# Hybrid encoder layers with forget, latent and cross attention, convolution, feed-forward

A Trainium2 kernel in Tile, and a series of changes to it. Each change is traced through the code, then its result is given.

For each layer, `run` calls `mixers` (forget-gated attention, convolution, latent attention), then `merge`, an output projection, `cross`, another projection and `ffn`. Most products use F32R high and low parts prepared by `split`, `split_scaled` or `apply_h`; TensorE accumulates in PSUM banks with the tags `d`, `S`, `T`, `o` and `n`, VectorE and ScalarE evacuate them, and with GpSimd they normalise and add. In layer 0, `begin` runs the preparatory steps that the letters of `ORDER` name, among them `cached_latents` and `memory`, which leave their results in the DRAM tiles `kc_scr`, `vc_scr`, `mk_scr` and `mv_scr`. The layers' norms collect eight squares per half with `sumsq8`, sum them over partitions in `mean_eps`, and spread the reciprocal root over all partitions with a diagonal and a matmul of ones. The scheduler derives semaphore waits from the recorded accesses of tiles, and each tag's `bufs` limits how many of its tiles are live.

## The kernel

This version passes the check below. Parts that the changes do not touch are left out, as marked.

~~~python
from contextlib import ExitStack
import numpy as np
import concourse.bass as bass
import concourse.tile as tile
from concourse import mybir
from concourse._compat import with_exitstack
F32 = mybir.dt.float32
F32R = mybir.dt.float32r
BF16 = mybir.dt.bfloat16
AF = mybir.ActivationFunctionType
ALU = mybir.AluOpType
AX = mybir.AxisListType
PSUM = bass.MemoryType.PSUM
DRAM = bass.MemoryType.DRAM
P = 128
NP_, NS = 512, 64
NT = NP_ + NS
HALF = ((0, 288), (288, 576))
EPS = 1e-6
DM = 1024
DFF = 2816
NMEM = 256
MLA_SCALE = (64 + 32) ** -0.5
CA_SCALE = 128 ** -0.5
SKEW = 4
CONV_AT = {11: (0,), -1: (1,), 0: (2,), 2: (3,)}
ORDER = "xwh0ltcbnLmM"
GEARLY, FEARLY = 3, 2
RAW, WH = 3, 10
LAT_AT, MEM_AT = (1,), ((0, 1), (), ())
STAGES, NACT = ((0, 4), (4, 9), (9, 14), (14, 18), (18, 22)), 14
APOOL, XPOOL, OPOOL = (0, 1, 2, 3), (0, 1, 2, 3, 4), (0, 1, 2, 3, 4)
DENSE, ATTN = ("d", "d", "S", "S"), ("d", "d", "n")
G_N, G_Q, G_KV, G_MEM, CW, BF, SC, FW, SF = 0, 48, 51, 53, 61, 73, 74, 90, 222
NPAR = 398
FQ, FK, CQ, CKV, CX, CC, CB, GATE, MIX, CAQ, UP, MK, NW8 = 0, 4, 8, 11, 13, 17, 21, 25, 49, 57, 61, 105, 109
class Weights:
    def __init__(self, pieces):
        self.pieces = pieces
    def cols(self, c, n):
        hi, lo = self.pieces[c // 512]
        o = c % 512
        return hi[:, o:o + n], lo[:, o:o + n]
class Kernel:
    def __init__(self, ctx, tc, I, O, L):
# ... lines 46 to 48 left out
        self.const = e(tc.tile_pool(name="const", bufs=1))
        self.raw = e(tc.tile_pool(name="raw", bufs=RAW))
        self.wp = e(tc.tile_pool(name="wp", bufs=WH))
        self.hp = e(tc.tile_pool(name="hp", bufs=16))
        self.xp = e(tc.tile_pool(name="xp", bufs=8))
        self.rp = e(tc.tile_pool(name="rp", bufs=1))
        self.sm = e(tc.tile_pool(name="sm", bufs=4))
        self.dram = e(tc.tile_pool(name="scr", bufs=1, space=DRAM))
        self.psum = e(tc.tile_pool(name="psum", bufs=1, space=PSUM))
        self.dtags, self.dcount = DENSE, 0
        c = self.const
        self.ident = c.tile([P, 128], F32, name="ident")
        self.cos = c.tile([P, NT], F32, name="cos")
        self.sin = c.tile([P, NT], F32, name="sin")
        self.ones = c.tile([P, 128], F32, name="ones")
        nc.vector.memset(self.ones, 1.0)
        self.negh = c.tile([P, 4], F32, name="negh")
        nc.vector.memset(self.negh, -0.5)
        self.identb = c.tile([P, 128], BF16, name="identb")
        self.masks = c.tile([P, 192], BF16, name="masks")
        self.bsel = c.tile([P, 259], F32R, name="bsel")
        self.bcol = c.tile([P, 10], F32, name="bcol")
        self.causal = self.masks[:, 0:128]
        self.causal2 = self.masks[:, 128:192]
        self.x_scr = self.dram.tile([8, P, NT], F32, name="x_scr")
        self.mk_scr = [self.dram.tile([4, P, NMEM], F32, name=f"mk_scr{l}") for l in range(L)]
        self.mv_scr = [self.dram.tile([2, P, 512], F32, name=f"mv_scr{l}") for l in range(L)]
        self.o_scr = [[self.dram.tile([4, P, NT], F32, name=f"o_scr{l}{k}") for k in range(3)] for l in range(L)]
        self.rm_scr = self.dram.tile([P, NMEM + 2], F32, name="rm_scr")
        self.kr_scr = [self.dram.tile([32, NT], F32, name=f"kr_scr{l}") for l in range(L)]
        self.kc_scr = [self.dram.tile([4, 2, P, 512], F32, name=f"kc_scr{l}") for l in range(L)]
        self.vc_scr = [self.dram.tile([4, P, 4, 256], F32, name=f"vc_scr{l}") for l in range(L)]
    def load_consts(self):
# ... lines 82 to 84 left out
        mraw = self.raw.tile([P, 1024], F32, tag="raw", name="mraw")
# ... lines 86 to 90 left out
    def bank(self, tag, shape=(P, 512)):
        return self.psum.tile(list(shape), F32, tag=tag, name="ps_" + tag, bufs={"d": 2, "S": 2, "T": 2, "o": 1, "n": 1}[tag])
    def dbank(self):
        self.dcount += 1
        return self.bank(self.dtags[self.dcount % len(self.dtags)])
    def act(self, out, in_, scale=1.0, func=AF.Copy, **k):
        self.nc.scalar.activation(out, in_, func, scale=scale, **k)
    def sub(self, out, a, b):
        self.nc.vector.tensor_tensor(out, a, b, op=ALU.subtract)
    def split(self, hi, lo, src):
        self.act(hi, src)
        self.sub(lo, src, hi.bitcast(F32))
    def split_scaled(self, hi, lo, src, scale):
        self.act(hi, src, scale=scale)
        self.nc.vector.scalar_tensor_tensor(lo, src, scale, hi.bitcast(F32), op0=ALU.mult, op1=ALU.subtract)
    def load_w(self, ap, cols):
        pieces = []
        for c0 in range(0, cols, 1024):
            n0 = min(1024, cols - c0)
            raw = self.raw.tile([P, 1024], F32, tag="raw", name="raw")
            self.nc.sync.dma_start(raw[:, :n0], ap[:, c0:c0 + n0])
            for c in range(0, n0, 512):
                n = min(512, n0 - c)
                hi = self.wp.tile([P, 512], F32R, tag="wh", name="wh")
                lo = self.wp.tile([P, 512], F32R, tag="wl", name="wl")
# ... lines 116 to 123 left out
    def dense_half(self, W, c0, M, acts, a, b):
        ps = self.dbank()
        out = ps[:M, :b - a]
        KT = len(acts)
        for kt in range(KT):
            hi, lo = acts[kt]
            K = hi.shape[0]
            wh, wl = W.cols(c0 + kt * M, M)
            self.mm3(out, (wh[:K], wl[:K]), (hi[:, a:b], lo[:, a:b]), kt == 0, kt == KT - 1)
        return out
    def tok_major(self, acts, t0, n, W, c0, N):
        ps = self.dbank()
        out = ps[:n, :N]
        KT = len(acts)
# ... lines 138 to 141 left out
    def w8(self, l, t):
        return self.load_w(self.I["w8"][l, t], 1024)
    def par(self, c, n=1):
        return self.prm[:, c:c + n] if c < FW else self.fprm[:, c - FW:c - FW + n]
    def rstd(self, acc, n, dim, pool):
        nc = self.nc
        c = 96 if n % 96 == 0 else 128
        ns = n // c
        ps = self.bank("n", [P, 512])
        for j in range(ns):
            nc.tensor.matmul(ps[:c, j:j + 1], acc[:, j * c:(j + 1) * c], self.ones[:, 0:1], start=True, stop=True)
        s = self.sm.tile([P, 4], F32, tag="s", name="s")
        nc.vector.tensor_scalar(s[:c, :ns], ps[:c, :ns], 1.0 / dim, EPS, op0=ALU.mult, op1=ALU.add)
        r = self.sm.tile([P, 4], F32, tag="r", name="r")
        nc.gpsimd.tensor_tensor(r[:c, :ns], s[:c, :ns], self.negh[:c, :ns], op=ALU.pow)
        d = pool.tile([P, 288], F32, tag="nd", name="nd", bufs=1)
        nc.vector.tensor_tensor(
            d[:c, :n].rearrange("p (j c) -> p j c", c=c),
            self.ident[:c, None, :c].to_broadcast([c, ns, c]),
            r[:c, :ns, None].to_broadcast([c, ns, c]),
            op=ALU.mult,
        )
        R = self.bank("n", [P, 512])
        nc.tensor.matmul(R[:, :n], self.ones[:c, :], d[:c, :n], start=True, stop=True)
        return R[:, :n]
    def sumsq_add(self, acc, ap, first, n, pool, eng=None):
        if first:
            self.act(acc, ap, func=AF.Square)
        else:
            q = pool.tile([P, 288], F32, tag="sq", name="sq", bufs=self.nsq)
            self.act(q[:, :n], ap, func=AF.Square)
            (eng or self.nc.vector).tensor_tensor(acc, acc, q[:, :n], op=ALU.add)
    def sums(self, pool, tag, n=2, bufs=4):
        return [pool.tile([P, 288], F32, tag=tag, name=tag, bufs=bufs) for _ in range(n)]
    def square(self, out, ap):
        self.act(out, ap, func=AF.Square)
    def square_pool(self, out, ap):
        self.nc.gpsimd.tensor_tensor(out, ap, ap, op=ALU.mult)
    def sumsq8(self, accs, ap, kt, pool, np_, square=None):
        square = square or self.square
        on_pool = kt in np_
        k = int(on_pool)
        if kt == 7:
            q = pool.tile([P, 288], F32, tag="sq", name="sq", bufs=self.nsq)
            square(q, ap)
            accs.append(q)
        elif kt == (np_[0] if on_pool else min(set(range(8)) - set(np_))):
            square(accs[k], ap)
        else:
            q = pool.tile([P, 288], F32, tag="sq", name="sq", bufs=self.nsq)
            square(q, ap)
            (self.nc.gpsimd if on_pool else self.nc.vector).tensor_tensor(accs[k], accs[k], q, op=ALU.add)
    def new_h(self):
        return [(self.hp.tile([P, NT], F32R, tag="h", name="hh"), self.hp.tile([P, NT], F32R, tag="h", name="hl"))
                for _ in range(8)]
    def mean_eps(self, acc):
        nc = self.nc
        ps = self.bank("T")
        for j in range(3):
            for i, t in enumerate(acc):
                nc.tensor.matmul(ps[:96, j:j + 1], t[:, j * 96:(j + 1) * 96], self.ones[:, 0:1],
                                 start=(i == 0), stop=(i == len(acc) - 1))
        s = self.sm.tile([P, 4], F32, tag="s", name="s")
        nc.vector.tensor_scalar(s[:96, 0:3], ps[:96, 0:3], 1.0 / DM, EPS, op0=ALU.mult, op1=ALU.add)
        return s
    def spread(self, r, tag, pool):
        d = pool.tile([P, 288], F32, tag="nd", name="nd", bufs=1)
        self.nc.vector.tensor_tensor(
            d[:96].rearrange("p (j c) -> p j c", c=96),
            self.ident[:96, None, :96].to_broadcast([96, 3, 96]),
            r[:96, 0:3, None].to_broadcast([96, 3, 96]),
            op=ALU.mult,
        )
        R = self.bank(tag)[:, :288]
        self.nc.tensor.matmul(R, self.ones[:96, :], d[:96], start=True, stop=True)
        return R
    def rpow(self, s):
        r = self.sm.tile([P, 4], F32, tag="r", name="r")
        self.nc.gpsimd.tensor_tensor(r[:96, 0:3], s[:96, 0:3], self.negh[:96, 0:3], op=ALU.pow)
        return r
    def apply_h(self, xs, kt, hf, g0, h):
        a, b = HALF[hf]
        g = (self.prm2 or self.prm)[:, g0 + kt:g0 + kt + 1]
        x, (hi, lo) = xs[kt][:, a:b], h[kt]
        self.act(hi[:, a:b], x, scale=g)
        self.nc.vector.scalar_tensor_tensor(lo[:, a:b], x, g, hi[:, a:b].bitcast(F32), op0=ALU.mult, op1=ALU.subtract)
    def set_rstd(self, s, hf, pool):
        a, b = HALF[hf]
        if hf == 0:
            self.rn = self.rp.tile([P, NT], F32, tag="rn", name="rn")
        self.act(self.rn[:, a:b], self.spread(self.rpow(s), "o", pool))
    def x_rstd(self, xs, hf, pool, square=None):
        a, b = HALF[hf]
        acc = self.sums(pool, "acc", 1, 2) if square or not XPOOL else self.sums(pool, "acc", bufs=2)
        for kt in range(8):
            self.sumsq8(acc, xs[kt][:, a:b], kt, pool, () if square else XPOOL, square)
        self.set_rstd(self.mean_eps(acc), hf, pool)
    def tok_rstd(self, r, n):
        nc = self.nc
        out = self.sm.tile([P, 8], F32, tag="rt", name="rt", bufs=2)
        ps = self.bank("T")
        for tt in range((n + 127) // 128):
            k = min(128, n - tt * 128)
            nc.tensor.matmul(ps[:k, tt:tt + 1], r[0:1, tt * 128:tt * 128 + k], self.ones[0:1, 0:1], start=True, stop=True)
        full = n // 128
        for a in range(0, full, 2):
# ... lines 248 to 251 left out
    def scaled(self, out, ps, a, b):
        self.nc.vector.tensor_tensor(out, ps, self.rn[:ps.shape[0], a:b], op=ALU.mult)
    def boundary(self, xs, m, acc, hf, g1, g2, h, pool):
        nc = self.nc
        a, b = HALF[hf]
        R = self.spread(self.rpow(self.mean_eps(acc)), "n", pool)
        for kt in range(8):
            t = pool.tile([P, 288], F32, tag="nt", name="nt", bufs=3)
            nc.vector.scalar_tensor_tensor(t, m[kt][:, a:b], self.par(g1 + kt), R, op0=ALU.mult, op1=ALU.mult)
            (nc.gpsimd if kt in APOOL else nc.vector).tensor_tensor(xs[kt][:, a:b], xs[kt][:, a:b], t, op=ALU.add)
            if h is not None:
                self.apply_h(xs, kt, hf, g2, h)
        if h is not None:
            self.x_rstd(xs, hf, pool)
    def out_proj(self, load, body, evac, m, finish, pool, skew=SKEW):
        nc = self.nc
        accs = [self.sums(pool, "pacc") for _ in range(2)]
        ws = {}
        def do(t, hf):
            if t not in ws:
                ws[t] = load(t)
            a, b = HALF[hf]
            ps = body(t, ws[t], hf)
            m2 = m[t][:, a:b]
            self.sumsq8(accs[hf], evac(m2, ps), t, pool, OPOOL)
        for t in range(8 - skew):
            do(t, 0)
            do(t, 1)
        for t in range(8 - skew, 8):
            do(t, 0)
        finish(0, accs[0])
        for t in range(8 - skew, 8):
            do(t, 1)
        finish(1, accs[1])
    def evac_copy(self, m2, ps):
        self.act(m2, ps)
        return m2
# ... lines 289 to 300 left out
    def memory_norm(self, mt, pool):
        acc = pool.tile([P, 288], F32, tag="acc", name="acc", bufs=2)
        for kt in range(8):
            if kt == 0:
                self.nc.gpsimd.tensor_tensor(acc[:, :NMEM], mt[:, 0], mt[:, 0], op=ALU.mult)
                continue
            q = pool.tile([P, 288], F32, tag="sq", name="sq", bufs=self.nsq)
            self.nc.gpsimd.tensor_tensor(q[:, :NMEM], mt[:, kt], mt[:, kt], op=ALU.mult)
            self.nc.vector.tensor_tensor(acc[:, :NMEM], acc[:, :NMEM], q[:, :NMEM], op=ALU.add)
        rm = pool.tile([P, NMEM + 2], F32, name="rm")
        self.act(rm[:, :NMEM], self.rstd(acc, NMEM, DM, pool))
        self.nc.vector.tensor_copy(rm[:, NMEM:NMEM + 2], self.tok_rstd(rm[:, :NMEM], NMEM)[:, 0:2])
        return rm
    def memory(self, l, src, rm, page, stage):
        nc, I, O = self.nc, self.I, self.O
        mn = []
        for kt in range(8):
            g = self.prms[l][:, G_MEM + kt:G_MEM + kt + 1]
            t = page()
            hi, lo = t[:, 0:NMEM], t[:, NMEM:2 * NMEM]
            self.split_scaled(hi, lo, src(kt), g)
            mn.append((hi, lo))
        for hd in range(4):
            W = self.w8(l, MK + hd)
            ps = self.dense_half(W, 0, 128, mn, 0, NMEM)
            f = stage()
            nc.vector.tensor_tensor(f, ps, rm[:, :NMEM], op=ALU.mult)
            nc.sync.dma_start(self.mk_scr[l][hd], f)
        nc.gpsimd.dma_start(O["mk"][l], self.mk_scr[l])
        for v in range(2):
            W = self.load_w(I["wcav"][l, v], 2048)
            for tt in range(2):
                ps = self.tok_major(mn, tt * 128, 128, W, 0, 256)
                f = stage()
                self.act(f, ps, scale=rm[:, NMEM + tt:NMEM + tt + 1])
                nc.scalar.dma_start(self.mv_scr[l][tt, :, v * 256:(v + 1) * 256], f)
        nc.scalar.dma_start(O["mv"][l], self.mv_scr[l])
    def memory_again(self, l, pool):
        rm = pool.tile([P, NMEM + 2], F32, name="rm")
        self.nc.sync.dma_start(rm, self.rm_scr)
        mt = []
        for i in range(2):
            mt.append(self.raw.tile([P, 1024], F32, tag="raw", name="raw"))
            self.nc.sync.dma_start(mt[i].rearrange("p (k m) -> p k m", m=NMEM), self.I["memT"][:, 4 * i:4 * i + 4])
        def page():
            return pool.tile([P, NT], F32R, tag="cp", name="mh", bufs=8)
        def stage():
            return self.bt.tile([P, 288], F32, tag="nt", name="mf", bufs=3)[:, :NMEM]
        self.memory(l, lambda kt: mt[kt // 4][:, kt % 4 * NMEM:kt % 4 * NMEM + NMEM], rm, page, stage)
    def cached_latents(self, l, pool):
        nc, I = self.nc, self.I
        cr = pool.tile([P, 2, 512], F32, tag="cr", name="cr", bufs=1)
        nc.sync.dma_start(cr, I["ckv_c"][l])
        ck = []
        for kt in range(2):
            hi = pool.tile([P, 512], F32R, tag="ch", name="ch", bufs=2)
            lo = pool.tile([P, 512], F32R, tag="cl", name="cl", bufs=2)
            self.split(hi, lo, cr[:, kt])
            ck.append((hi, lo))
        W = self.load_w(I["ukv"][l, 0], 1024)
        for pr in range(4):
            ps = self.dense_half(W, pr * 256, 128, ck, 0, 512)
            k = pool.tile([P, 2, 512], F32R, tag="k", name="k", bufs=2)
            self.split(k[:, 0], k[:, 1], ps)
            nc.sync.dma_start(self.kc_scr[l][pr].rearrange("k p n -> p k n"), k.bitcast(F32))
        W = self.load_w(I["ukv"][l, 1], 1024)
        for v in range(2):
            vt = pool.tile([P, 2, 4, 256], F32R, tag="vt", name="vt", bufs=2)
            for kt in range(4):
                ps = self.tok_major(ck, kt * 128, 128, W, v * 512, 256)
                self.split_v(vt[:, :, kt].rearrange("p q (s d) -> p q s d", d=64), ps)
            nc.sync.dma_start(self.vc_scr[l][2 * v:2 * v + 2].rearrange("q p k d -> p q k d"), vt.bitcast(F32))
# ... lines 373 to 377 left out
    def softmax_rows(self, S, p, nm, sums, i, n):
        nc = self.nc
        nc.vector.tensor_reduce(nm[:, i:i + 1], S, axis=AX.X, op=ALU.max, negate=True)
        nc.scalar.activation(p, S, AF.Exp, bias=nm[:, i:i + 1], scale=1.0, accum_out=sums[:, i:i + 1])
    def attn_head(self, scores, mask, v, par, of, pool):
        nc = self.nc
        mm = nc.tensor.matmul
        nm = self.sm.tile([P, 4], F32, tag="nm", name="nm")
        sums = self.sm.tile([P, 4], F32, tag="sums", name="sums")
        rec = self.sm.tile([P, 4], F32, tag="rec", name="rec")
        ps = []
        pt = [pool.tile([P, 640], F32, tag="p", name="p", bufs=3) for _ in range(2)]
        for i in range(4):
            n = 128 * (i + 1)
            S = self.bank("S", [P, 512])
# ... lines 393 to 404 left out
        for grp in ((0,), (1, 3), (2,)):
            T = self.bank("T", [P, 512])
# ... lines 407 to 413 left out
            hi = pool.tile([P, 512], F32R, tag="pth", name="pth", bufs=self.npt)
            lo = pool.tile([P, 512], F32R, tag="ptl", name="ptl", bufs=self.npt)
# ... lines 416 to 424 left out
        t = pool.tile([P, 512], F32, tag="ot", name="ot", bufs=1)
        self.act(t[a:a + 64, :], o[b:b + 64, :])
        nc.vector.tensor_tensor(of[a:a + 64, 0:512], o[a:a + 64, :], t[a:a + 64, :], op=ALU.add)
    def attn_sample(self, scores, mask, vc, vn, of, pool):
        nc = self.nc
        mm = nc.tensor.matmul
        nm = self.sm.tile([P, 4], F32, tag="nm", name="nm")
        sums = self.sm.tile([P, 4], F32, tag="sums", name="sums")
        rec = self.sm.tile([P, 4], F32, tag="rec", name="rec")
        p = self.xp.tile([P, NT], F32, tag="x", name="p_s")
        Ss = []
        for hf, (a, b) in enumerate(HALF):
            S = self.bank("S", [P, 512])
# ... lines 438 to 449 left out
        T = self.bank("T", [P, 512])
# ... lines 451 to 454 left out
        hi = pool.tile([P, 512], F32R, tag="pth", name="pth", bufs=self.npt)
        lo = pool.tile([P, 512], F32R, tag="ptl", name="ptl", bufs=self.npt)
        self.split(hi, lo, T)
        hl2 = pool.tile([P, 128], F32R, tag="ph2", name="ph2", bufs=1)
# ... lines 459 to 465 left out
        t = pool.tile([P, 64], F32, tag="ost", name="ost", bufs=2)
        t2 = pool.tile([P, 64], F32, tag="os2", name="os2", bufs=2)
# ... lines 468 to 471 left out
        T = self.bank("T", [P, 512])
# ... lines 473 to 475 left out
    def forget_bias(self, l, z, pool):
# ... lines 477 to 479 left out
        def t(name):
            return self.xp.tile([P, NT], F32, tag="x", name=name)
# ... lines 482 to 502 left out
        for src, n in ((lf, 512), (lc, NT)):
            cum = t("cum")
            nc.vector.tensor_tensor_scan(cum[r, :n], zero[r, :n], src[r, :n], 0.0, op0=ALU.add, op1=ALU.add)
            ch = self.xp.tile([P, NT], F32R, tag="x", name="ch")
            cl = self.xp.tile([P, NT], F32R, tag="x", name="cl")
            self.split(ch[r, :n], cl[r, :n], cum[r, :n])
            parts.append((n, ch, cl))
        def rows():
            return [[self.bias_rows(n, ch, cl, g, pool) for g in range(2)] for n, ch, cl in parts]
        return rows
    def bias_rows(self, n, ch, cl, g, pool):
# ... lines 514 to 521 left out
        def col(c):
            return self.bcol[:, c:c + 1]
        br = pool.tile([P, n], F32R, tag=f"br{n}", name="br", bufs=2)
        bl = pool.tile([P, 512 if n == 512 else 256], F32R, tag=f"bl{n}", name="bl", bufs=2)
# ... lines 526 to 535 left out
    def token_values(self, acts, W, c0, pool, out=None, rt=None):
        vts = []
        for tt in range(5):
            n = 128 if tt < 4 else 64
            ps = self.tok_major(acts, tt * 128, n, W, c0, 256)
            vt = pool.tile([P, 2, 4, 64], F32R, tag="v" if tt < 4 else "v4", name="vt", bufs=5 if tt < 4 else 1)
            if out is not None:
                f = pool.tile([P, 256], F32, tag="vf", name="vf", bufs=2)
# ... lines 544 to 550 left out
    def zero_q(self):
        self.qbd = []
        for i in range(2):
            ts = [self.const.tile([P, 128], F32R, name=f"qbd{i}{j}") for j in range(2)]
# ... lines 555 to 562 left out
    def stack_q(self, src, q, scale, pool):
        t = pool.tile([P, 512], F32R, tag="q1", name="q1", bufs=3)
# ... lines 565 to 567 left out
    def fox_bias(self, l, h, pool, W=None):
        nc, I = self.nc, self.I
        W = W or self.load_w(I["krff"][l], 320)
        z = self.xp.tile([P, NT], F32, tag="x", name="z")
        krf = self.xp.tile([P, NT], F32, tag="x", name="krf")
        for a, b in HALF:
            ps = self.dense_half(W, 0, 40, h, a, b)
            self.scaled(krf[0:32, a:b], ps[0:32], a, b)
            nc.vector.tensor_tensor(z[32:40, a:b], ps[32:40], self.rn[32:40, a:b], op=ALU.mult)
        nc.vector.tensor_scalar(z[32:40], z[32:40], self.prm[32:40, BF:BF + 1], None, op0=ALU.add)
        bias = self.forget_bias(l, z, pool)
        self.rope(krf, krf, 32)
        nc.scalar.dma_start(self.O["kr"][l], krf[0:32])
        nc.gpsimd.dma_start(self.kr_scr[l], krf[0:32])
        return bias
    def fox(self, l, h, bias, ob):
        nc, tc, I, O = self.nc, self.tc, self.I, self.O
        mm = nc.tensor.matmul
        with tc.tile_pool(name=f"fox{l}", bufs=1, reuse_waits="tile") as pool:
            rt = self.tok_rstd(self.rn, NT)
            for pr in range(4):
                if pr % 2 == 0:
                    W = self.load_w(I["wv"][l, pr // 2], 2048)
                    v = self.token_values(h, W, 0, pool, out=O["fv"][l, pr // 2], rt=rt)
                ksh = pool.tile([P, NT], F32R, tag="ksh", name="ksh", bufs=2)
                ksl = pool.tile([P, NT], F32R, tag="ksl", name="ksl", bufs=2)
                W = self.w8(l, FQ + pr)
                qf = self.xp.tile([P, NT], F32, tag="x", name="qf")
# ... lines 596 to 600 left out
                W = self.w8(l, FK + pr)
                kf = self.xp.tile([P, NT], F32, tag="x", name="kf")
# ... lines 603 to 606 left out
                for q in range(2):
                    k = pool.tile([P, 512], F32R, tag="k1", name="k1", bufs=3)
                    kb = pool.tile([P, 512], F32R, tag="k2", name="k2", bufs=2)
                    qb = pool.tile([P, 512], F32R, tag="q2", name="q2", bufs=2)
# ... lines 611 to 620 left out
                cr = pool.tile([P, 512], F32, tag="cr", name="cr", bufs=2)
                nc.sync.dma_start(cr, I["fox_kc"][l, pr])
                self.split(ksh[:, 0:512], ksl[:, 0:512], cr)
                cv = pool.tile([P, 4, 2, 64], F32, tag="cr", name="cv", bufs=2)
                nc.sync.dma_start(cv, I["fox_vc"][l, pr])
                vs = pool.tile([P, 4, 4, 64], F32R, tag="vs", name="vs", bufs=2)
# ... lines 627 to 637 left out
                of = self.xp.tile([P, NT], F32, tag="x", name="of")
# ... lines 639 to 659 left out
    def rope(self, out, src, n):
        nc = self.nc
        sh = self.xp.tile([P, NT], F32, tag="x", name="rs")
# ... lines 663 to 666 left out
    def mla(self, l, h, oc):
        nc, tc, I, O = self.nc, self.tc, self.I, self.O
        mm = nc.tensor.matmul
        with tc.tile_pool(name=f"lat{l}", bufs=1, reuse_waits="tile") as lp:
            with tc.tile_pool(name=f"latt{l}", bufs=1, reuse_waits="tile") as pool:
                cq, ckv, krp, krs = self.latents(l, h, lp, pool)
            if not (l == 0 and str(CONV_AT[-1][0]) in ORDER):
                self.conv(l, h, self.o_scr[l][0], CONV_AT[-1])
            with tc.tile_pool(name=f"mla{l}", bufs=1, reuse_waits="tile") as pool:
                self.mla_heads(l, h, cq, ckv, krp, krs, oc, pool)
    def latents(self, l, h, lp, pool):
        nc, I, O = self.nc, self.I, self.O
        if True:
            def latent(t0, n, g0, dim, tag, out=None):
                f = [pool.tile([P, NT], F32, tag=tag + "f", name="latf", bufs=n) for i in range(n)]
                accs = [pool.tile([P, 288], F32, tag="acc", name="acc", bufs=2) for _ in range(2)]
                for i in range(n):
                    W = self.w8(l, t0 + i)
# ... lines 685 to 688 left out
                res = [(lp.tile([P, NT], F32R, tag=tag, name="lath", bufs=2 * n),
                        lp.tile([P, NT], F32R, tag=tag, name="latl", bufs=2 * n)) for _ in range(n)]
                for hf, (a, b) in enumerate(HALF):
                    R = self.rstd(accs[hf], b - a, dim, pool)
# ... lines 693 to 702 left out
            krr = pool.tile([32, NT], F32, tag="krr", name="krr", bufs=1)
            nc.sync.dma_start(krr, self.kr_scr[l])
            krp = lp.tile([100, 512], F32R, tag="krp", name="krp", bufs=1)
            krs = lp.tile([96, NT], F32R, tag="krs", name="krs", bufs=1)
            cr = pool.tile([32, 512], F32, tag="krc", name="krc", bufs=1)
# ... lines 708 to 713 left out
    def mla_heads(self, l, h, cq, ckv, krp, krs, oc, pool):
        nc, I, O = self.nc, self.I, self.O
        mm = nc.tensor.matmul
        if True:
            qr = pool.tile([100, 2 * NT], F32R, tag="qr", name="qr", bufs=1)
            mr = self.raw.tile([P, 1024], F32, tag="raw", name="mr")
# ... lines 720 to 723 left out
            k2 = [pool.tile([P, 512], F32R, name=f"k2{q}") for q in range(2)]
# ... lines 725 to 728 left out
            for g in range(2):
                self.dtags = DENSE
                W = self.load_w(I["uq"][l, 0, :, g * 384:(g + 1) * 384], 384)
                qf = self.xp.tile([P, NT], F32, tag="x", name="qf")
# ... lines 733 to 735 left out
                rf = self.xp.tile([P, NT], F32, tag="x", name="rf")
                self.rope(rf, qf, P)
                rh = self.xp.tile([P, NT], F32R, tag="x", name="rh")
                rl = self.xp.tile([P, NT], F32R, tag="x", name="rl")
# ... lines 740 to 742 left out
                for pq in range(2):
# ... lines 744 to 751 left out
                    q1 = [pool.tile([P, 512], F32R, tag="q1", name="q1", bufs=3) for _ in range(2)]
                    k1 = [pool.tile([P, 512], F32R, tag="k1", name="k1", bufs=3) for _ in range(2)]
                    ksh = pool.tile([P, NT], F32R, tag="ksh", name="ksh", bufs=1)
                    ksl = pool.tile([P, NT], F32R, tag="ksl", name="ksl", bufs=1)
                    vs = pool.tile([P, 4, 256], F32R, tag="vs", name="vs", bufs=1)
# ... lines 757 to 774 left out
                    of = self.xp.tile([P, NT], F32, tag="x", name="of")
# ... lines 776 to 801 left out
    def pads(self, u, col):
        self.nc.gpsimd.tensor_copy(u[:, 0:2], self.par(col, 2))
        self.nc.gpsimd.tensor_copy(u[:, 514:516], self.par(col + 2, 2))
    def state(self, dst, u):
        self.nc.gpsimd.tensor_copy(dst[:, 0:2], u[:, 512:514])
        self.nc.gpsimd.tensor_copy(dst[:, 2:4], u[:, 578:580])
    def begin(self, h, bpool):
        nc, tc, I = self.nc, self.tc, self.I
        with tc.tile_pool(name="n0", bufs=1, reuse_waits="tile") as pool:
            mt = pool.tile([P, 8, NMEM], F32, name="mt")
            with tc.tile_pool(name="lat", bufs=1, reuse_waits="tile") as lp:
                st = {}
                def x_in():
                    st["xs"] = []
                    for kt in range(8):
                        st["xs"].append(self.xp.tile([P, NT], F32, tag="x", name="x"))
                        nc.sync.dma_start(st["xs"][kt], I["xT"][kt])
                    nc.sync.dma_start(self.ident, I["cst"][:, 0:128])
                def h_():
                    for hf in range(2):
                        for kt in range(8):
                            self.apply_h(st["xs"], kt, hf, G_N, h)
                        self.x_rstd(st["xs"], hf, pool, self.square_pool)
                def krff():
                    st["W"] = self.load_w(I["krff"][0], 320)
                def bias():
                    st["bias"] = self.fox_bias(0, h, bpool, st.get("W"))
                def mem_in():
                    nc.sync.dma_start(mt, I["memT"])
                def norm():
                    st["rm"] = rm = self.memory_norm(mt, pool)
                    nc.sync.dma_start(self.rm_scr, rm)
                def mem(l):
                    self.memory(l, lambda kt: mt[:, kt], st["rm"],
                                lambda: pool.tile([P, 512], F32R, tag="mh", name="mh", bufs=8),
                                lambda: pool.tile([P, NMEM], F32, tag="mf", name="mf", bufs=4))
                f = dict(x=x_in, h=h_, w=krff, b=bias, t=mem_in, n=norm, c=self.load_consts,
                         m=lambda: mem(0), M=lambda: mem(1), l=lambda: self.cached_latents(0, lp), L=lambda: self.cached_latents(1, lp))
                f["0"] = lambda: self.conv(0, h, self.o_scr[0][0], (0,))
                f["1"] = lambda: self.conv(0, h, self.o_scr[0][0], (1,))
                for k in ORDER:
                    f[k]()
        self.nsq = 3
        return st["bias"]
    def mixers(self, l, h):
        with self.tc.tile_pool(name=f"fb{l}", bufs=1, reuse_waits="tile") as pool:
            bias = self.fox_bias(l, h, pool) if l else self.begin(h, pool)
            self.fox(l, h, bias, self.o_scr[l][1])
        self.mla(l, h, self.o_scr[l][2])
    def conv(self, l, h, scr, js):
        nc, O = self.nc, self.O
        for j in js:
            if j == 0:
                self.cst = self.sm.tile([P, 4, 4], F32, tag="cst", name="cst", bufs=1)
                self.rsq = self.xp.tile([P, NT], F32, tag="x", name="rsq")
                nc.vector.tensor_tensor(self.rsq, self.rn, self.rn, op=ALU.mult)
            st = self.cst
            cc = self.xp.tile([P, NT], F32, tag="x", name="cc")
            cb = self.xp.tile([P, NT], F32, tag="x", name="cb")
            u = self.xp.tile([P, 580], F32, tag="x", name="u")
            y = self.xp.tile([P, 580], F32, tag="x", name="y")
            self.pads(u, SC + 4 * j)
            W = self.w8(l, CC + j)
            for a, b in HALF:
                nc.vector.tensor_tensor(cc[:, a:b], self.dense_half(W, 0, 128, h, a, b), self.rsq[:, a:b], op=ALU.mult)
            W = self.w8(l, CX + j)
            for a, b in HALF:
                ps = self.dense_half(W, 0, 128, h, a, b)
                e = min(b, 512)
                nc.vector.tensor_tensor(u[:, a + 2:e + 2], ps[:, :e - a], cc[:, a:e], op=ALU.mult)
                if b > 512:
                    nc.vector.tensor_tensor(u[:, 516:580], ps[:, 512 - a:], cc[:, 512:], op=ALU.mult)
            W = self.w8(l, CB + j)
            for a, b in HALF:
                self.scaled(cb[:, a:b], self.dense_half(W, 0, 128, h, a, b), a, b)
            self.conv_taps(y[:, 0:578], u, CW + j, 4)
            self.state(st[:, j], u)
            nc.vector.tensor_tensor(cb[:, 0:512], cb[:, 0:512], y[:, 0:512], op=ALU.mult)
            nc.vector.tensor_tensor(cb[:, 512:], cb[:, 512:], y[:, 514:578], op=ALU.mult)
            nc.sync.dma_start(scr[j], cb)
            if j == 3:
                nc.gpsimd.dma_start(O["conv"][l], st)
    def merge(self, l, h, pool):
        nc, I, O = self.nc, self.I, self.O
        def gate(br, j):
            W = self.w8(l, GATE + 8 * br + j)
            sg = self.xp.tile([P, NT], F32, tag="x", name="sg")
# ... lines 889 to 892 left out
        def pair(tag):
            return (pool.tile([P, NT], F32R, tag=tag, name=tag + "h", bufs=16 if tag == "mhl" else 8),
                    pool.tile([P, NT], F32R, tag=tag, name=tag + "l", bufs=16 if tag == "mhl" else 8))
        mf = [pool.tile([P, NT], F32, tag="mf", name="mf", bufs=8) for _ in range(8)]
# ... lines 897 to 899 left out
        for br in range(3):
            src = []
            for j in range(4):
                f = self.xp.tile([P, NT], F32, tag="x", name="of")
# ... lines 904 to 907 left out
            for j in range(8):
# ... lines 909 to 911 left out
                tm = self.xp.tile([P, NT], F32, tag="x", name="tm") if br else None
# ... lines 913 to 919 left out
                if br == 2:
                    c = (pool.tile([P, NT], F32R, tag="mhl", name="mh", bufs=16),
                         pool.tile([P, NT], F32R, tag="mhl", name="ml", bufs=16))
# ... lines 923 to 926 left out
    def cross(self, l, h, oh, pool):
        nc, I = self.nc, self.I
        mm = nc.tensor.matmul
        qs = [(pool.tile([P, NT], F32R, tag="cq", name="cqh", bufs=8),
               pool.tile([P, NT], F32R, tag="cq", name="cql", bufs=8)) for _ in range(4)]
        def qdo(t, hf, W):
            a, b = HALF[hf]
            ps = self.dense_half(W, 0, 128, h, a, b)
            f = self.bt.tile([P, 288], F32, tag="nt", name="nt", bufs=3)
# ... lines 936 to 938 left out
        def mem(k_ap, v_ap):
            out = []
            for tag, ap in (("mk", k_ap), ("mv", v_ap)):
                r = pool.tile([P, 2, 256], F32, tag="mr", name="mr", bufs=2)
                nc.sync.dma_start(r, ap)
                hi = pool.tile([P, 2, 256], F32R, tag=tag, name=tag + "h", bufs=4)
                lo = pool.tile([P, 2, 256], F32R, tag=tag, name=tag + "l", bufs=4)
                self.split(hi, lo, r)
                out.append((hi, lo))
            return out
        for pr in range(2):
            mk, mv = mem(self.mk_scr[l][2 * pr:2 * pr + 2].rearrange("h p m -> p h m"),
                         self.mv_scr[l][:, :, 256 * pr:256 * pr + 256].rearrange("t p d -> p t d"))
            for q in range(2):
                hd = 2 * pr + q
                qh, ql = qs[hd]
                nm = self.sm.tile([P, 4], F32, tag="nm", name="nm")
                sums = self.sm.tile([P, 4], F32, tag="sums", name="sums")
                rec = self.sm.tile([P, 4], F32, tag="rec", name="rec")
                ps = []
                for i2 in range(2):
                    S = self.bank("S", [P, 2, 256])
                    p = pool.tile([P, 2, 256], F32, tag="p", name="p", bufs=4)
# ... lines 962 to 974 left out
                for j in range(2):
                    T = self.bank("T", [P, 512])
                    for i in range(4):
                        nc.tensor.transpose(T[:, 128 * i:128 * i + 128], ps[i // 2][:, i % 2, 128 * j:128 * j + 128], self.ident)
                    hi = pool.tile([P, 512], F32R, tag="pth", name="pth", bufs=self.npt)
                    lo = pool.tile([P, 512], F32R, tag="ptl", name="ptl", bufs=self.npt)
# ... lines 981 to 988 left out
            nm = self.sm.tile([P, 4], F32, tag="nm", name="nm")
            sums = self.sm.tile([P, 4], F32, tag="sums", name="sums")
            rec = self.sm.tile([P, 4], F32, tag="rec", name="rec")
            S = self.bank("S", [P, 2, 256])
            p = pool.tile([P, 2, 256], F32, tag="p", name="p", bufs=4)
# ... lines 994 to 1003 left out
            T = self.bank("T", [P, 512])
# ... lines 1005 to 1008 left out
            hi = pool.tile([P, 512], F32R, tag="pth", name="pth", bufs=self.npt)
            lo = pool.tile([P, 512], F32R, tag="ptl", name="ptl", bufs=self.npt)
# ... lines 1011 to 1015 left out
            t = pool.tile([P, 128], F32, tag="cot", name="cot", bufs=1)
            self.act(t[0:64], o[0:64, 0:128])
            self.act(t[64:128], o[64:128, 128:256])
            T = self.bank("T", [P, 512])
# ... lines 1020 to 1022 left out
    def ffn(self, l, h, m, xs, finish, pool):
        nc, I, O = self.nc, self.I, self.O
        st = pool.tile([P, 44, 4], F32, tag="fst", name="fst", bufs=1)
        self.fprm = pool.tile([P, NPAR - FW], F32, tag="fprm", name="fprm", bufs=1)
# ... lines 1027 to 1036 left out
        def done(j, us):
            ys = []
            for k in range(2):
                f = j + 22 * k
                y = pool.tile([P, 580], F32, tag="y", name="y", bufs=3)
# ... lines 1042 to 1045 left out
            t = pool.tile([P, NT], F32, tag="at", name="at", bufs=1)
            nc.vector.tensor_tensor(t[:, 0:512], ys[0][:, 0:512], ys[1][:, 0:512], op=ALU.mult)
            nc.vector.tensor_tensor(t[:, 512:], ys[0][:, 514:578], ys[1][:, 514:578], op=ALU.mult)
            hi = pool.tile([P, NT], F32R, tag="act", name="ah", bufs=NACT)
            lo = pool.tile([P, NT], F32R, tag="act", name="al", bufs=NACT)
            self.split(hi, lo, t)
            acts[j] = (hi, lo)
        def start(j):
            us = [pool.tile([P, 580], F32, tag="u", name="u", bufs=4) for _ in range(2)]
            for k in range(2):
                self.pads(us[k], SF + 4 * (j + 22 * k))
            W = [self.w8(l, UP + 2 * j + k) for k in range(2)]
# ... lines 1058 to 1063 left out
        def down(j0, j1):
            def load(t):
                return self.load_w(I["down"][l, t, :, j0 * 128:j1 * 128], (j1 - j0) * 128)
            def body(t, W, hf):
                return self.dense_half(W, 0, 128, [acts[j] for j in range(j0, j1)], *HALF[hf])
            if j1 == 22:
                nc.gpsimd.dma_start(O["ffn"][l], st)
                def evac(m2, ps):
                    nc.vector.tensor_tensor(m2, ps, m2, op=ALU.add)
                    return m2
                self.out_proj(load, body, evac, m, finish, self.bt, skew=8)
                return
            for t in range(8):
                W = load(t)
# ... lines 1078 to 1090 left out
        m.extend(pool.tile([P, 580], F32, tag="mf", name="m", bufs=8) for _ in range(8))
# ... lines 1092 to 1097 left out
    def run(self):
        nc, tc, I, O = self.nc, self.tc, self.I, self.O
        self.prms, self.prm2 = [], None
        for l in range(self.L):
            t = self.const.tile([P, FW], F32, name=f"prm{l}")
# ... lines 1103 to 1108 left out
        for l in range(self.L):
            self.mixers(l, h)
            with tc.tile_pool(name=f"bt{l}", bufs=1, reuse_waits="tile") as self.bt:
                with tc.tile_pool(name=f"mix{l}", bufs=1, reuse_waits="tile") as pool:
                    mhl = self.merge(l, h, pool)
                    m = [pool.tile([P, NT], F32, tag="mf", name="m", bufs=8) for _ in range(8)]
                    xs = []
                    for kt in range(8):
                        t = self.xp.tile([P, NT], F32, tag="x", name="x")
                        nc.sync.dma_start(t, (I["xT"] if l == 0 else self.x_scr)[kt])
                        xs.append(t)
                    h = self.new_h()
                    self.out_proj(lambda t: self.w8(l, MIX + t),
                                  lambda t, W, hf: self.dense_half(W, 0, 128, mhl, *HALF[hf]), self.evac_copy, m,
                                  lambda hf, acc: self.boundary(xs, m, acc, hf, G_N + 8, G_N + 16, h, self.bt), self.bt)
                    for k in MEM_AT[1 + l]:
                        self.memory_again(k, pool)
                with tc.tile_pool(name=f"ca{l}", bufs=1, reuse_waits="tile") as pool:
                    oh = [(pool.tile([P, NT], F32R, tag="oh", name="ohh", bufs=8),
                           pool.tile([P, NT], F32R, tag="oh", name="ohl", bufs=8)) for _ in range(4)]
                    self.cross(l, h, oh, pool)
                    m = [pool.tile([P, NT], F32, tag="cq", name="m", bufs=8) for _ in range(8)]
                    h = self.new_h()
                    wy = {}
                    def load_o(t):
                        if t % 2 == 0:
                            wy[0] = self.load_w(I["w4"][l, 12 + t // 2], 1024)
                        return wy[0]
                    self.out_proj(load_o, lambda t, W, hf: self.dense_half(W, (t % 2) * 512, 128, oh, *HALF[hf]),
                                  self.evac_copy, m,
                                  lambda hf, acc: self.boundary(xs, m, acc, hf, G_N + 24, G_N + 32, h, self.bt), self.bt, skew=8)
                with tc.tile_pool(name=f"ffn{l}", bufs=1, reuse_waits="tile") as pool:
                    m = []
                    h2 = self.new_h() if l + 1 < self.L else None
                    prm = self.prms[min(l + 1, self.L - 1)]
                    def finish(hf, acc):
                        a, b = HALF[hf]
                        self.prm2 = prm
# ... lines 1147 to 1155 left out
def _tiles(W, n=128):
    K, M = W.shape
    return W.reshape(K // P, P, M // n, n).transpose(2, 1, 0, 3).reshape(M // n, P, K // P * n)
def _feat(v):
    return v.reshape(-1, P).T
def layouts(i):
    L = i["w_in"].shape[0]
# ... lines 1163 to 1193 left out
        def states(s, n):
            t = s.reshape(2, n, P).transpose(2, 1, 0)
            return np.concatenate([np.zeros_like(t), t], axis=2).reshape(P, 4 * n)
# ... lines 1197 to 1228 left out
    d["cst"] = np.concatenate([np.eye(P, dtype=np.float32), causal, causal2, bsel, bcol,
                               np.tile(cos, (8, 1)), np.tile(np.concatenate([-sin, sin]), (4, 1))], axis=1)
    return {k: np.ascontiguousarray(v) for k, v in d.items()}
def out_shapes(L):
    return {"yT": (8, P, NT), "fk": (L, 4, P, NT), "fv": (L, 2, NT, 256), "lf": (L, 8, NT), "ckv": (L, P, 2, NT),
            "kr": (L, 32, NT), "conv": (L, P, 4, 4), "ffn": (L, P, 44, 4), "mk": (L, 4, P, NMEM), "mv": (L, 2, P, 512)}
def results(r, L):
    def ps(a):
        return a[:, None, :NP_], a[:, None, NP_:]
# ... lines 1238 to 1242 left out
    kr = ps(r["kr"].transpose(0, 2, 1))
    def st(a, n):
        a = a.reshape(L, P, n, 2, 2).transpose(3, 0, 4, 2, 1).reshape(2, L, 1, 2, n * P)
        return a[0], a[1]
# ... lines 1247 to 1253 left out
def hybrid_encoder(ctx: ExitStack, tc: tile.TileContext, I, O, L):
    Kernel(ctx, tc, I, O, L).run()
def kernel(**inputs):
# ... lines 1257 to 1260 left out
    L = inputs["w_in"].shape[0]
    data = layouts(inputs)
    nc = _bacc.Bacc("TRN2", target_bir_lowering=False, num_devices=1)
    I = {k: nc.dram_tensor(f"in_{k}_dram", v.shape, F32, kind="ExternalInput").ap() for k, v in data.items()}
    O = {k: nc.dram_tensor(f"out_{k}_dram", s, F32, kind="ExternalOutput").ap() for k, s in out_shapes(L).items()}
# ... lines 1266 to 1270 left out
~~~

## The check

Each version is built for the chip and then run in the instruction-level simulator with its race detector on. The run must end, and the outputs must be finite and agree with the reference within bounds. A version can fail by a data race (a PSUM bank conflict among them), a semaphore race, a deadlock, NaN or inf, wrong values, a read of memory that it has not written, or a refusal by the build. The simulator fills memory that was never written with NaN and refuses most reads of bytes that still belong to an earlier tile. Tile gives a tile its slot at its first write; tiles of one tag take their slots in the order in which the code first writes them, while other ready work may be reordered; a deadlock over slots is found when the kernel is built.

## Change 1, to the kernel above

~~~diff
--- before.py
+++ after.py
@@ -24,10 +24,10 @@
 CA_SCALE = 128 ** -0.5
 SKEW = 4
 CONV_AT = {11: (0,), -1: (1,), 0: (2,), 2: (3,)}
-ORDER = "xwh0ltcbnLmM"
+ORDER = "lxwh0tcbn"
 GEARLY, FEARLY = 3, 2
 RAW, WH = 3, 10
-LAT_AT, MEM_AT = (1,), ((0, 1), (), ())
+MEM_AT = ((0,), (1,))
 STAGES, NACT = ((0, 4), (4, 9), (9, 14), (14, 18), (18, 22)), 14
 APOOL, XPOOL, OPOOL = (0, 1, 2, 3), (0, 1, 2, 3, 4), (0, 1, 2, 3, 4)
 DENSE, ATTN = ("d", "d", "S", "S"), ("d", "d", "n")
@@ -1121,7 +1121,7 @@
                     self.out_proj(lambda t: self.w8(l, MIX + t),
                                   lambda t, W, hf: self.dense_half(W, 0, 128, mhl, *HALF[hf]), self.evac_copy, m,
                                   lambda hf, acc: self.boundary(xs, m, acc, hf, G_N + 8, G_N + 16, h, self.bt), self.bt)
-                    for k in MEM_AT[1 + l]:
+                    for k in MEM_AT[l]:
                         self.memory_again(k, pool)
                 with tc.tile_pool(name=f"ca{l}", bufs=1, reuse_waits="tile") as pool:
                     oh = [(pool.tile([P, NT], F32R, tag="oh", name="ohh", bufs=8),
~~~

The change shortens `ORDER` to start with `l` and to omit `L`, `m` and `M`, deletes `LAT_AT`, and has `run` call `memory_again` for each layer through `MEM_AT[l]`. Two things are to be checked: whether every `kc_scr[l]` and `vc_scr[l]` is written before `mla` of that layer reads it, and whether `memory_again` fills `mk_scr[l]` and `mv_scr[l]` before `cross` reads them.

`cached_latents(l, pool)` writes `self.kc_scr[l][pr]` and `self.vc_scr[l][2 * v:2 * v + 2]` for its own `l` only. `begin` binds it twice, as `l` for layer 0 and as `L` for layer 1, and runs what `for k in ORDER` names. The new string names l, x, w, h, 0, t, c, b and n. Layer 0 is filled there, ahead of its `mla`.

For layer 1, `mixers` takes `self.fox_bias(l, h, pool) if l`, then `fox`, then `self.mla(l, h, self.o_scr[l][2])`. The binding `L=lambda: self.cached_latents(1, lp)` stays uncalled, so `kc_scr[1]` and `vc_scr[1]` are DRAM tiles without a write.

`MEM_AT[l]` gives `(0,)` and `(1,)`. `memory_again` writes four heads of `mk_scr[l]` and the two-by-two blocks of `mv_scr[l]` in `mix{l}`, before `cross` in `ca{l}`, and key `n` still saves `rm_scr`. That place holds. Layer 1's `mla` precedes its `mix1`, however, and what it loads from `kc_scr[1]` is entirely the NaN fill.

Verdict: it produces NaN or inf.

Result: the version produced NaN or inf.

~~~text
NonfiniteError: kc_scr1_107 has 65536 nan elements, 100%
~~~

## Change 2, to the kernel above

~~~diff
--- before.py
+++ after.py
@@ -845,7 +845,12 @@
         return st["bias"]
     def mixers(self, l, h):
         with self.tc.tile_pool(name=f"fb{l}", bufs=1, reuse_waits="tile") as pool:
-            bias = self.fox_bias(l, h, pool) if l else self.begin(h, pool)
+            if l == 0:
+                bias = self.begin(h, pool)
+            else:
+                bias = self.fox_bias(l, h, pool)
+                with self.tc.tile_pool(name=f"lat{l}", bufs=1, reuse_waits="tile") as lp:
+                    self.cached_latents(l, lp)
             self.fox(l, h, bias, self.o_scr[l][1])
         self.mla(l, h, self.o_scr[l][2])
     def conv(self, l, h, scr, js):
@@ -1121,7 +1126,7 @@
                     self.out_proj(lambda t: self.w8(l, MIX + t),
                                   lambda t, W, hf: self.dense_half(W, 0, 128, mhl, *HALF[hf]), self.evac_copy, m,
                                   lambda hf, acc: self.boundary(xs, m, acc, hf, G_N + 8, G_N + 16, h, self.bt), self.bt)
-                    for k in MEM_AT[1 + l]:
+                    for k in MEM_AT[l]:
                         self.memory_again(k, pool)
                 with tc.tile_pool(name=f"ca{l}", bufs=1, reuse_waits="tile") as pool:
                     oh = [(pool.tile([P, NT], F32R, tag="oh", name="ohh", bufs=8),
~~~

The change adds a `cached_latents` call in a `lat{l}` pool to `mixers` for later layers, and indexes `MEM_AT` by `l` instead of `1 + l`. Two things are to be checked: whether repeated writes of `kc_scr`, `vc_scr`, `mk_scr`, `mv_scr` and the outputs are ordered against their other accesses, and whether the tiles of `lat{l}` and `memory_again` fit and get slots without a deadlock.

`kc_scr[1]` and `vc_scr[1]` are written by key `L` and again in `lat1`, both times from `I["ckv_c"][1]` and `I["ukv"][1]`. `MEM_AT[0]` is `(0, 1)` and `MEM_AT[1]` is `()`, so `memory_again` repeats both layers in `mix0` from `memT` and `rm_scr`. These are `scr` tiles, so the scheduler makes each rewrite wait for earlier writes and reads. The rewrite of `mk_scr[l]` waits for the copy into `O["mk"][l]`; the Trainium skill's DMA page says the full count means landed data, so the second output copy follows the first. `mv` goes the same way.

`lat1` holds 36,864 bytes per partition and closes before `fox1`, whose tiles take at least 50,176 in the same space. `mix0` holds `mf` 18,432, `mhl` 36,864, `cp` 18,432 and `rm` 1,032 bytes. With the printed tiles of the pools still open, about 138,000 bytes, that stays under the about 208 KiB that the Trainium skill's SBUF page leaves, 224 KiB less 16 KiB.

Two of three `raw` slots hold `mt`, last read in the `split_scaled` loop before any `load_w`. The first call's eight `cp` pages and `rm` are last read before the second call writes its own, so no slot wait closes a circle.

Verdict: it passes the check.

Result: the version passed the check.

## Change 3, on top of change 2

~~~diff
--- before.py
+++ after.py
@@ -24,10 +24,10 @@
 CA_SCALE = 128 ** -0.5
 SKEW = 4
 CONV_AT = {11: (0,), -1: (1,), 0: (2,), 2: (3,)}
-ORDER = "xwh0ltcbnLmM"
+ORDER = "lxwh0tcbn"
 GEARLY, FEARLY = 3, 2
 RAW, WH = 3, 10
-LAT_AT, MEM_AT = (1,), ((0, 1), (), ())
+MEM_AT = ((0,), (1,))
 STAGES, NACT = ((0, 4), (4, 9), (9, 14), (14, 18), (18, 22)), 14
 APOOL, XPOOL, OPOOL = (0, 1, 2, 3), (0, 1, 2, 3, 4), (0, 1, 2, 3, 4)
 DENSE, ATTN = ("d", "d", "S", "S"), ("d", "d", "n")
@@ -831,12 +831,8 @@
                 def norm():
                     st["rm"] = rm = self.memory_norm(mt, pool)
                     nc.sync.dma_start(self.rm_scr, rm)
-                def mem(l):
-                    self.memory(l, lambda kt: mt[:, kt], st["rm"],
-                                lambda: pool.tile([P, 512], F32R, tag="mh", name="mh", bufs=8),
-                                lambda: pool.tile([P, NMEM], F32, tag="mf", name="mf", bufs=4))
                 f = dict(x=x_in, h=h_, w=krff, b=bias, t=mem_in, n=norm, c=self.load_consts,
-                         m=lambda: mem(0), M=lambda: mem(1), l=lambda: self.cached_latents(0, lp), L=lambda: self.cached_latents(1, lp))
+                         l=lambda: self.cached_latents(0, lp))
                 f["0"] = lambda: self.conv(0, h, self.o_scr[0][0], (0,))
                 f["1"] = lambda: self.conv(0, h, self.o_scr[0][0], (1,))
                 for k in ORDER:
~~~

The change shortens `ORDER` to start with `l` and to omit `L`, `m` and `M`, sets `MEM_AT` to one entry per layer, and removes `mem` and unused names. Two things are to be checked: whether the remaining `cached_latents` calls write each layer's `kc_scr` and `vc_scr` before `mla` reads them, and whether `memory_again` writes each layer's `mk_scr` and `mv_scr` before `cross` reads them.

Key `l` heads `ORDER` and calls `self.cached_latents(0, lp)`, whose printed inputs are `I["ckv_c"][0]` and `I["ukv"][0]`; it takes nothing from `x_in`. Layer 1 gets its call from `mixers`, inside `lat1`, ahead of `self.fox` and `self.mla`. Each call covers `pr` 0 to 3 of `kc_scr[l]` and slices 0:2 and 2:4 of `vc_scr[l]`, so all four entries of both exist. They are tiles of the `scr` pool, and a later read waits for the recorded writes. Each layer's `mla` finds its own data.

`MEM_AT[0]` is `(0,)` and `MEM_AT[1]` is `(1,)`, so layer `l` runs `memory_again(l, pool)` in `mix{l}`. It loads `rm_scr`, which key `n` stored in `begin`, and `memT`. `memory` writes heads 0 to 3 of `mk_scr[l]`, and for `tt` and `v` in 0 and 1 the blocks of `mv_scr[l]`, which fill [2, P, 512]. `cross` comes afterwards in `ca{l}` and its `mem` loads wait for these writes. The nine letters of `ORDER` all remain keys of `f`.

Verdict: it passes the check.

Result: the version passed the check.

## Change 4, to the kernel above

~~~diff
--- before.py
+++ after.py
@@ -62,6 +62,7 @@
         self.sin = c.tile([P, NT], F32, name="sin")
         self.ones = c.tile([P, 128], F32, name="ones")
         nc.vector.memset(self.ones, 1.0)
+        self.ones_r = self.ones.bitcast(F32R)
         self.negh = c.tile([P, 4], F32, name="negh")
         nc.vector.memset(self.negh, -0.5)
         self.identb = c.tile([P, 128], BF16, name="identb")
@@ -152,18 +153,28 @@
             nc.tensor.matmul(ps[:c, j:j + 1], acc[:, j * c:(j + 1) * c], self.ones[:, 0:1], start=True, stop=True)
         s = self.sm.tile([P, 4], F32, tag="s", name="s")
         nc.vector.tensor_scalar(s[:c, :ns], ps[:c, :ns], 1.0 / dim, EPS, op0=ALU.mult, op1=ALU.add)
+        return self.on_all(self.rpow(s, c, ns), "n", pool, c, ns)
+    def rpow(self, s, c=96, ns=3):
         r = self.sm.tile([P, 4], F32, tag="r", name="r")
-        nc.gpsimd.tensor_tensor(r[:c, :ns], s[:c, :ns], self.negh[:c, :ns], op=ALU.pow)
-        d = pool.tile([P, 288], F32, tag="nd", name="nd", bufs=1)
+        self.nc.gpsimd.tensor_tensor(r[:c, 0:ns], s[:c, 0:ns], self.negh[:c, 0:ns], op=ALU.pow)
+        return r
+    def on_all(self, r, tag, pool, c=96, ns=3):
+        nc = self.nc
+        r2 = self.sm.tile([P, 6], F32R, tag="r2", name="r2", bufs=2)
+        nc.vector.tensor_copy(r2[:c, 0:ns], r[:c, 0:ns])
+        self.sub(r2[:c, ns:2 * ns], r[:c, 0:ns], r2[:c, 0:ns].bitcast(F32))
+        d = pool.tile([P, 576], F32R, tag="nd", name="nd", bufs=1)
         nc.vector.tensor_tensor(
-            d[:c, :n].rearrange("p (j c) -> p j c", c=c),
-            self.ident[:c, None, :c].to_broadcast([c, ns, c]),
-            r[:c, :ns, None].to_broadcast([c, ns, c]),
+            d[:c, :2 * c * ns].rearrange("p (j c) -> p j c", c=c),
+            self.ident[:c, None, :c].to_broadcast([c, 2 * ns, c]),
+            r2[:c, :2 * ns, None].bitcast(F32).to_broadcast([c, 2 * ns, c]),
             op=ALU.mult,
         )
-        R = self.bank("n", [P, 512])
-        nc.tensor.matmul(R[:, :n], self.ones[:c, :], d[:c, :n], start=True, stop=True)
-        return R[:, :n]
+        n = c * ns
+        R = self.bank(tag)[:, :n]
+        for k in range(2):
+            nc.tensor.matmul(R, self.ones_r[:c], d[:c, k * n:k * n + n], start=(k == 0), stop=(k == 1))
+        return R
     def sumsq_add(self, acc, ap, first, n, pool, eng=None):
         if first:
             self.act(acc, ap, func=AF.Square)
@@ -184,7 +195,10 @@
         if kt == 7:
             q = pool.tile([P, 288], F32, tag="sq", name="sq", bufs=self.nsq)
             square(q, ap)
-            accs.append(q)
+            add = self.nc.vector.tensor_tensor
+            if len(accs) > 1:
+                add(accs[0], accs[0], accs[1], op=ALU.add)
+            add(accs[0], accs[0], q, op=ALU.add)
         elif kt == (np_[0] if on_pool else min(set(range(8)) - set(np_))):
             square(accs[k], ap)
         else:
@@ -198,27 +212,10 @@
         nc = self.nc
         ps = self.bank("T")
         for j in range(3):
-            for i, t in enumerate(acc):
-                nc.tensor.matmul(ps[:96, j:j + 1], t[:, j * 96:(j + 1) * 96], self.ones[:, 0:1],
-                                 start=(i == 0), stop=(i == len(acc) - 1))
+            nc.tensor.matmul(ps[:96, j:j + 1], acc[0][:, j * 96:(j + 1) * 96], self.ones[:, 0:1], start=True, stop=True)
         s = self.sm.tile([P, 4], F32, tag="s", name="s")
         nc.vector.tensor_scalar(s[:96, 0:3], ps[:96, 0:3], 1.0 / DM, EPS, op0=ALU.mult, op1=ALU.add)
         return s
-    def spread(self, r, tag, pool):
-        d = pool.tile([P, 288], F32, tag="nd", name="nd", bufs=1)
-        self.nc.vector.tensor_tensor(
-            d[:96].rearrange("p (j c) -> p j c", c=96),
-            self.ident[:96, None, :96].to_broadcast([96, 3, 96]),
-            r[:96, 0:3, None].to_broadcast([96, 3, 96]),
-            op=ALU.mult,
-        )
-        R = self.bank(tag)[:, :288]
-        self.nc.tensor.matmul(R, self.ones[:96, :], d[:96], start=True, stop=True)
-        return R
-    def rpow(self, s):
-        r = self.sm.tile([P, 4], F32, tag="r", name="r")
-        self.nc.gpsimd.tensor_tensor(r[:96, 0:3], s[:96, 0:3], self.negh[:96, 0:3], op=ALU.pow)
-        return r
     def apply_h(self, xs, kt, hf, g0, h):
         a, b = HALF[hf]
         g = (self.prm2 or self.prm)[:, g0 + kt:g0 + kt + 1]
@@ -229,7 +226,7 @@
         a, b = HALF[hf]
         if hf == 0:
             self.rn = self.rp.tile([P, NT], F32, tag="rn", name="rn")
-        self.act(self.rn[:, a:b], self.spread(self.rpow(s), "o", pool))
+        self.act(self.rn[:, a:b], self.on_all(self.rpow(s), "o", pool))
     def x_rstd(self, xs, hf, pool, square=None):
         a, b = HALF[hf]
         acc = self.sums(pool, "acc", 1, 2) if square or not XPOOL else self.sums(pool, "acc", bufs=2)
@@ -254,7 +251,7 @@
     def boundary(self, xs, m, acc, hf, g1, g2, h, pool):
         nc = self.nc
         a, b = HALF[hf]
-        R = self.spread(self.rpow(self.mean_eps(acc)), "n", pool)
+        R = self.on_all(self.rpow(self.mean_eps(acc)), "n", pool)
         for kt in range(8):
             t = pool.tile([P, 288], F32, tag="nt", name="nt", bufs=3)
             nc.vector.scalar_tensor_tensor(t, m[kt][:, a:b], self.par(g1 + kt), R, op0=ALU.mult, op1=ALU.mult)
~~~

The change replaces `spread` with `on_all`, which broadcasts a high and a low F32R part of `r` by two matmuls, and makes `sumsq8` fold its partial sums into `accs[0]`, which alone `mean_eps` reads. Two things are to be checked: whether `accs[0]` holds all eight squares once when `mean_eps` reads it, and whether the matmuls over `d` accumulate both parts of `r` into `R` accurately.

`x_rstd` with `XPOOL` passes two tiles. `kt` 0 sets `accs[1]` and 1 to 4 add to it on GpSimd; 5 sets `accs[0]` and 6 adds to it. At 7 the code adds `accs[1]` and then `q` into `accs[0]`: 2 + 5 + 1 squares, each once. `out_proj` passes two `pacc` tiles with the same `OPOOL`, and `t` reaches 7 last in each half. With `square` given there is one tile, `len(accs) > 1` is false, and seven squares plus `q` make eight. `acc[0]` is the full sum in each of these cases.

In `on_all`, columns 0 to `ns` of `r2` hold the F32R value and the next `ns` hold `r` minus it. The identity product puts them on diagonals in `d`, at columns 0 to `n` and `n` to `2n`; 2·96·3 is 576, the tile's width, and 2·128·2 is 512. The first matmul starts the bank and the second, with `start` false, adds; the Trainium skill's PSUM page states this rule. Multiplying by 0 and 1 is exact, so `R` is high plus low.

Verdict: it passes the check.

Result: the version passed the check.

## Change 5, on top of change 4

~~~diff
--- before.py
+++ after.py
@@ -195,10 +195,7 @@
         if kt == 7:
             q = pool.tile([P, 288], F32, tag="sq", name="sq", bufs=self.nsq)
             square(q, ap)
-            add = self.nc.vector.tensor_tensor
-            if len(accs) > 1:
-                add(accs[0], accs[0], accs[1], op=ALU.add)
-            add(accs[0], accs[0], q, op=ALU.add)
+            accs.append(q)
         elif kt == (np_[0] if on_pool else min(set(range(8)) - set(np_))):
             square(accs[k], ap)
         else:
~~~

The change makes `sumsq8` append the last square `q` to `accs` at `kt == 7` instead of adding `accs[1]` and `q` into `accs[0]`. Two things are to be checked: whether the tiles that `mean_eps` reads from `acc` together contain all eight squares, and whether the slots of the `sq` tile `q` and of `accs[1]` are released in time for later tiles of their tags.

`mean_eps`, in the version it starts from, runs one matmul per `j`, over `acc[0][:, j * 96:(j + 1) * 96]`, and divides by `DM`. With `XPOOL` and `OPOOL` equal to `(0, 1, 2, 3, 4)`, `sumsq8` puts `kt` 0 to 4 into `accs[1]`, 5 and 6 into `accs[0]`, and 7 into `q`, which now only joins the list. The one tile that is read holds two of the eight squares. In `begin`, where `square_pool` is passed and `accs` has one tile, it holds seven.

The mean of squares therefore lacks six of its terms in `boundary` and in the `x_rstd` that follows. For squares of like size, the reciprocal root comes out at twice its value, and it scales `m` before the addition to `xs` and `h` through `self.rn`.

`accs[1]` ends its use at the GpSimd add of `kt` 4, and `q` at its own write. A release depends on a tile's recorded accessors, so both slots return and nothing stalls. The kernel runs to its end with wrongly scaled activations.

Verdict: it gives wrong values.

Result: the version gave wrong values.

~~~text
output 0 (1, 512, 1024): relative error 1.406e+00 (under 2e-2 is asked for); farthest at (0, 311, 354): -19.179031372070312 for -0.9520746469497681
output 1 (1, 64, 1024): relative error 1.404e+00 (under 2e-2 is asked for); farthest at (0, 48, 121): -20.24758529663086 for -4.331943988800049
output 2 (2, 1, 512, 8, 64): relative error 9.281e-01 (under 2e-2 is asked for); farthest at (1, 0, 474, 6, 21): 11.621339797973633 for 4.259584426879883
output 3 (2, 1, 512, 8, 64): relative error 9.270e-01 (under 2e-2 is asked for); farthest at (1, 0, 20, 7, 14): 8.50356674194336 for 2.0019407272338867
output 4 (2, 1, 512, 8): relative error 1.263e+00 (under 2e-2 is asked for); farthest at (1, 0, 287, 5): -6.1797590255737305 for -1.4024100303649902
[cut]
~~~

## Change 6, on top of change 2

~~~diff
--- before.py
+++ after.py
@@ -1126,7 +1126,7 @@
                     self.out_proj(lambda t: self.w8(l, MIX + t),
                                   lambda t, W, hf: self.dense_half(W, 0, 128, mhl, *HALF[hf]), self.evac_copy, m,
                                   lambda hf, acc: self.boundary(xs, m, acc, hf, G_N + 8, G_N + 16, h, self.bt), self.bt)
-                    for k in MEM_AT[l]:
+                    for k in MEM_AT[1 + l]:
                         self.memory_again(k, pool)
                 with tc.tile_pool(name=f"ca{l}", bufs=1, reuse_waits="tile") as pool:
                     oh = [(pool.tile([P, NT], F32R, tag="oh", name="ohh", bufs=8),
~~~

The change restores the index `1 + l` into `MEM_AT` in `run`, while `mixers` keeps its added `cached_latents` call for later layers. Two things are to be checked: whether `mk_scr[l]` and `mv_scr[l]` of every layer are written before `cross` reads them, and whether both writes of `kc_scr[1]` and `vc_scr[1]` are ordered with each other and before the reads in `mla`.

`MEM_AT` is `((0, 1), (), ())`, and `1 + l` picks entries 1 and 2 for the two layers, both empty, so `memory_again` is not called. `ORDER` ends in `nLmM`: `t` has loaded `mt`, `n` has set `st["rm"]`, and `m` and `M` run `memory` for layers 0 and 1. Each writes heads 0 to 3 of `mk_scr[l]` and the four `tt`, `v` blocks of `mv_scr[l]`. All this lies in `begin`, ahead of either `cross`, whose loads wait for the recorded writes of these DRAM tiles.

`kc_scr[1]` and `vc_scr[1]` are written under key `L` and again in `lat1`. Both calls cover `pr` 0 to 3 and `v` 0 and 1 from `I["ckv_c"][1]` and `I["ukv"][1]`, so the values agree. The tiles are tracked, and the second write waits for the first. `self.mla(l, h, self.o_scr[l][2])` follows in `mixers`, so its reads wait on the second. `lat1` needs 36,864 bytes per partition and closes before `fox1`, whose tiles need at least 50,176 in that space.

Verdict: it passes the check.

Result: the version passed the check.

## Change 7, on top of change 2

~~~diff
--- before.py
+++ after.py
@@ -24,10 +24,10 @@
 CA_SCALE = 128 ** -0.5
 SKEW = 4
 CONV_AT = {11: (0,), -1: (1,), 0: (2,), 2: (3,)}
-ORDER = "xwh0ltcbnLmM"
+ORDER = "lxwh0tcbn"
 GEARLY, FEARLY = 3, 2
 RAW, WH = 3, 10
-LAT_AT, MEM_AT = (1,), ((0, 1), (), ())
+MEM_AT = ((0,), (1,))
 STAGES, NACT = ((0, 4), (4, 9), (9, 14), (14, 18), (18, 22)), 14
 APOOL, XPOOL, OPOOL = (0, 1, 2, 3), (0, 1, 2, 3, 4), (0, 1, 2, 3, 4)
 DENSE, ATTN = ("d", "d", "S", "S"), ("d", "d", "n")
@@ -184,7 +184,10 @@
         if kt == 7:
             q = pool.tile([P, 288], F32, tag="sq", name="sq", bufs=self.nsq)
             square(q, ap)
-            accs.append(q)
+            add = self.nc.vector.tensor_tensor
+            if len(accs) > 1:
+                add(accs[0], accs[0], accs[1], op=ALU.add)
+            add(accs[0], accs[0], q, op=ALU.add)
         elif kt == (np_[0] if on_pool else min(set(range(8)) - set(np_))):
             square(accs[k], ap)
         else:
~~~

The change shortens `ORDER`, gives `MEM_AT` one entry per layer, deletes `LAT_AT`, and makes `sumsq8` add `accs[1]` and the last square into `accs[0]` instead of appending it. Two things are to be checked: whether `memory_again` writes each layer's `mk_scr` and `mv_scr` before `cross` reads them, and whether the sum `mean_eps` takes over `acc` counts every square exactly once.

`MEM_AT[l]` is `(0,)` and then `(1,)`, so `memory_again(l, pool)` runs in `mix{l}` with the `rm_scr` that key `n` stored. It writes all four heads of `mk_scr[l]` and the four blocks of `mv_scr[l]` before `cross` in `ca{l}`; these tracked DRAM tiles make the loads wait. `kc_scr` gets layer 0 from key `l` and layer 1 from `mixers`. This place holds.

`mean_eps` loops `for i, t in enumerate(acc)` and accumulates a matmul over every tile of the list, with `start=(i == 0)`. In `out_proj`, and in `x_rstd` called without `square`, the list has two tiles. `accs[1]` holds the squares of `kt` 0 to 4. At `kt == 7` `accs[1]` and `q` are added into `accs[0]`, which then holds all eight, but `accs[1]` stays in the list.

The sum therefore counts 8 + 5 = 13 squares over the same `DM`. For squares of like size the reciprocal root is sqrt(8/13), about 0.78, of its value, in every `boundary` and the norm after it. The activations and the outputs built on them are wrong.

Verdict: it gives wrong values.

Result: the version gave wrong values.

~~~text
output 0 (1, 512, 1024): relative error 3.391e-01 (under 2e-2 is asked for); farthest at (0, 188, 879): 1.7521307468414307 for 7.013001441955566
output 1 (1, 64, 1024): relative error 3.332e-01 (under 2e-2 is asked for); farthest at (0, 51, 385): 4.82454252243042 for 9.025045394897461
output 2 (2, 1, 512, 8, 64): relative error 1.959e-01 (under 2e-2 is asked for); farthest at (1, 0, 24, 7, 1): 2.0250415802001953 for 3.4818835258483887
output 3 (2, 1, 512, 8, 64): relative error 1.959e-01 (under 2e-2 is asked for); farthest at (1, 0, 422, 5, 55): -2.673698902130127 for -3.9207382202148438
output 4 (2, 1, 512, 8): relative error 1.902e-01 (under 2e-2 is asked for); farthest at (1, 0, 193, 3): -1.8608812093734741 for -2.6823198795318604
[cut]
~~~
